# A change to a kernel

A Trainium2 kernel in raw Bass. Each change is traced through the code before it is run; then its result is given, and at the end why.

## The inputs

From the reference program:

~~~python
D_MODEL = 1024
BATCH = 1
SEQ = 1024
DEPTH = 2
RET_HEADS = 4
RET_DK = 128
RET_DV = 256
RET_CHUNK = 128
RET_QK_W = RET_HEADS * RET_DK
RET_V_W = RET_HEADS * RET_DV
DN_HEADS = 8
DN_DK = 128
DN_DV = 128
DN_CHUNK = 64
DN_QK_W = DN_HEADS * DN_DK
DN_V_W = DN_HEADS * DN_DV
CONV_K = 4
CONV_W = 2 * DN_QK_W + DN_V_W
ROPE_BASE = 10000.0
EPS = 1e-6
SPLITS = (RET_QK_W, RET_QK_W, RET_V_W, RET_V_W,
          DN_QK_W, DN_QK_W, DN_V_W, DN_V_W, DN_HEADS, DN_HEADS,
          D_MODEL, D_MODEL)
IN_W = sum(SPLITS)
kernel_name = "hybrid_retention_gated_deltanet_parallel"
_drawn_inputs = setup_inputs
def setup_inputs(seed: int = 0) -> dict:
    key = jax.random.key(seed)
    ks = jax.random.split(key, 12)
    f32 = jnp.float32
    x = jax.random.normal(ks[0], (BATCH, SEQ, D_MODEL), f32)
    norm_gain = 1.0 + 0.02 * jax.random.normal(ks[1], (DEPTH, D_MODEL), f32)
    w_in = jax.random.normal(ks[2], (DEPTH, D_MODEL, IN_W), f32) * D_MODEL ** -0.5
    conv_w = jax.random.normal(ks[3], (DEPTH, CONV_K, CONV_W), f32) * CONV_K ** -0.5
    a_log = jnp.log(jax.random.uniform(ks[4], (DEPTH, DN_HEADS), f32, 1.0, 16.0))
    dt = jnp.exp(jax.random.uniform(ks[5], (DEPTH, DN_HEADS), f32, np.log(1e-3), np.log(1e-1)))
    dt_bias = dt + jnp.log(-jnp.expm1(-dt))
    dn_norm_gain = 1.0 + 0.02 * jax.random.normal(ks[6], (DEPTH, DN_DV), f32)
    w_up_ret = jax.random.normal(ks[7], (DEPTH, RET_V_W, D_MODEL), f32) * RET_V_W ** -0.5
    w_up_dn = jax.random.normal(ks[8], (DEPTH, DN_V_W, D_MODEL), f32) * DN_V_W ** -0.5
    w_out = jax.random.normal(ks[9], (DEPTH, D_MODEL, D_MODEL), f32) * D_MODEL ** -0.5
    final_gain = 1.0 + 0.02 * jax.random.normal(ks[10], (D_MODEL,), f32)
    return {"x": x, "norm_gain": norm_gain, "w_in": w_in, "conv_w": conv_w, "a_log": a_log,
            "dt_bias": dt_bias, "dn_norm_gain": dn_norm_gain, "w_up_ret": w_up_ret,
            "w_up_dn": w_up_dn, "w_out": w_out, "final_gain": final_gain}
def setup_inputs(seed=0):
    import zlib
    import numpy as np
    out = dict(_drawn_inputs(seed))
    spreads = {}
    factors = {'dn_norm_gain': 6.295, 'final_gain': 2.92}
    for name, (base, spread) in spreads.items():
        noise = np.random.default_rng([zlib.crc32(name.encode()), seed]).standard_normal(out[name].shape)
        drawn = base * np.exp(spread * noise) if base else spread * noise
        out[name] = __import__('jax').numpy.asarray(drawn.astype(out[name].dtype))
    for name, factor in factors.items():
        out[name] = (out[name] * factor).astype(out[name].dtype)
    return out
~~~

## The kernel

This version passes the check below. Parts that the changes do not touch are left out, as marked.

~~~python
from contextlib import ExitStack
import numpy as np
import concourse.bass as bass
from concourse import mybir
F32 = mybir.dt.float32
F32R = mybir.dt.float32r
ALU = mybir.AluOpType
ACT = mybir.ActivationFunctionType
P = 128
D_MODEL, SEQ, DEPTH = 1024, 1024, 2
KT = D_MODEL // P
HALF = 512
NHALF = SEQ // HALF
CPH = HALF // P
NCH = SEQ // P
RH, RDV = 4, 256
DH = 8
DK = 128
TAPS = 4
EPS = 1e-6
IN_W = 9232
RQ0, RK0, RV0, RZ0 = 0, 512, 1024, 2048
DQ0, DK0, DV0, DZ0 = 3072, 4096, 5120, 6144
BA0, GR0, GD0 = 7168, 7184, 8208
LEVELS = [2, 4, 8, 16, 32, 64]
BLK_BA, BLK_KVQ0, BLK_HEADS = 0, 2, 5
BLK_UPD = BLK_HEADS + 6 * DH - 3
BLK_RET = BLK_UPD + KT
BLK_UPR = BLK_RET + 6 * RH
BLK_OUT = BLK_UPR + KT
NBLK = BLK_OUT + KT
C_ID, C_UP, C_NEG, C_M1, C_LV, C_ONE = 0, P, 2 * P, 3 * P, 4 * P, 10 * P
C_ALL = 11 * P
ROW_CONV, ROW_NG, ROW_DN, ROW_FG = 0, 96, 104, 105
ROWS = 113
ARENA = 21056
class Signal:
    def __init__(self, handle, per):
        self.sem, self.per = handle, per
    def after(self, t, k):
        return t * self.per + (self.per + k)
# ... lines 42 to 62 left out
def deltanet_schedule(hf, fills):
    s = [("tokens",), 4, ("khat_back",), 2, ("grams",), 3, ("x_first",), 1]
    for n in range(len(LEVELS)):
        s += [("inv_y", n), 1, ("inv_xt", n), 2]
        if n < len(LEVELS) - 1:
            s += [("inv_x", n), 1 + n % 2]
    s += [("w",), 1]
    for c in range(CPH):
        s += [("v_new", c), 1, ("state_out", c), 1]
    s += [3, ("o_back",)]
    steps, left = [], fills
    for x in s:
        if isinstance(x, int):
            x = min(x, left)
            left -= x
            if x:
                steps.append(("fill", x))
        else:
            steps.append(x)
    if left:
        steps.insert(len(steps) - 1, ("fill", left))
    return steps
def build(nc, x, norm_gain, w_in, conv_w, a_log, dt_bias, dn_gain, w_up_ret, w_up_dn, w_out, final_gain,
          masks, rope, ret, out):
    ctx = ExitStack()
    with ctx:
        def sb(name, shape, dt=F32):
            return ctx.enter_context(nc.sbuf_tensor(name, shape, dt))
        def signal(name, per):
            s = Signal(ctx.enter_context(nc.semaphore(name)), per)
            signals.append(s)
            return s
        def plain(name):
            return ctx.enter_context(nc.semaphore(name))
# ... lines 97 to 108 left out
        dngh = sb("dngh", [P, 1])
        negh = sb("negh", [P, 16])
# ... lines 111 to 113 left out
        def bcast4(ap):
            return ap.unsqueeze(1).to_broadcast([P, CPH, P])
        place = {"at": 0}
        def plan():
            place["at"] = 0
# ... lines 119 to 135 left out
        kqv = ar("kqv", [P, 3, SEQ])
        sz = ar("sz", [P, SEQ])
        gate_t = ar("gate_t", [P, 2, HALF])
        sq = ar("sq", [P, 2, HALF])
# ... lines 140 to 142 left out
        nrm = ar("nrm", [P, 4, 8])
        kh, khT, kd, kw, vb = (ar(n, [P, CPH, P]) for n in ("kh", "khT", "kd", "kw", "vb"))
        dec, decb, egc, qd = (ar(n, [P, CPH, P]) for n in ("dec", "decb", "egc", "qd"))
        lT, aT, xT, xx, yy, nw = (ar(n, [P, CPH, P]) for n in ("lT", "aT", "xT", "xx", "yy", "nw"))
        t0 = ar("t0", [P, CPH, P])
        on = ar("on", [P, CPH, P])
# ... lines 149 to 188 left out
        dense_ps = ctx.enter_context(nc.psum_tensor("dense_ps", [P, 2, HALF], F32))
        wk = [ctx.enter_context(nc.psum_tensor(f"work{n}", [P, HALF], F32)) for n in range(6)]
        def chunks(bank):
            return wk[bank][:, :].rearrange("p (c t) -> p c t", c=CPH)
        x_dram = nc.dram_tensor("x_scratch", [KT, P, SEQ], F32)
        gate_dram = nc.dram_tensor("gate_scratch", [2, KT, P, SEQ], F32)
        y_dram = nc.dram_tensor("y_scratch", [KT, P, SEQ], F32)
        row_dram = nc.dram_tensor("row_scratch", [2, DH, SEQ], F32)
# ... lines 197 to 222 left out
        raw_ok = signal("raw_ready", 6)
        conv_s = signal("conv_steps", 24)
        th_ok = signal("tanh_ready", 8)
        kqv_ok = signal("kqv_ready", 6)
# ... lines 227 to 231 left out
        sq_ok = signal("squares_ready", 4)
        tok_ps = signal("tokens_psum", 2)
# ... lines 234 to 240 left out
        lT_ok, aT_ok, l1_ok = signal("lT_ready", 2), signal("attnT_ready", 2), signal("l1_ready", 2)
# ... lines 242 to 247 left out
        osq_ok, og_s, og_p, on_ok = signal("o_squares", 2), signal("o_norm_steps", 8), signal("o_power", 2), signal("o_normed", 2)
        ob_ps, ob_ok = signal("o_back_psum", 2), signal("o_ready", 2)
# ... lines 250 to 271 left out
        def settled(eng):
            eng.sem_inc(waited, 1)
        block = ctx.enter_context(nc.Block())
        def w_src(t, what, col=0):
            return what[t, :, bass.ds(col, P)].rearrange("(k p) n -> p k n", p=P)
# ... lines 277 to 282 left out
            def load_w(g, src, parts=1):
                eng.wait_ge(w_lo_ok.sem, w_lo_ok.after(g, 0))
                settled(eng)
                for a in range(parts):
                    ks = slice(a * KT // parts, (a + 1) * KT // parts)
                    eng.dma_start(w_raw[:, ks, :], src[:, ks, :]).then_inc(w_in_ok.sem, 16)
# ... lines 289 to 378 left out
        def _(eng):
            def turn(bank, blocks, cols_each=P):
                for c, src in enumerate(blocks):
                    mm = eng.transpose(wk[bank][:, c * P:(c + 1) * P], src, ident)
                return mm
# ... lines 384 to 402 left out
            def dense(*a, **kw):
                for _ in dense_pieces(*a, **kw):
                    pass
# ... lines 406 to 416 left out
            def norm_sums(t):
                for k in range(KT):
                    eng.wait_ge(n_sq.sem, n_sq.after(t, k + 1))
                    for b in range(NHALF):
                        mm = eng.matmul(wk[b][:, :], ones, nsq[:, k % 2, b * HALF:(b + 1) * HALF],
                                        start=(k == 0), stop=(k == KT - 1))
                    mm.then_inc(n_ps.sem, 1)
            with eng.Fori(0, DEPTH) as lay:
# ... lines 425 to 451 left out
                def delta_head(h, last):
                    t = eng.snap(l * DH + h)
                    m = eng.snap(n + h * 6)
                    def stream(hf):
                        js = range(3) if hf == 0 else range(0 if last else 3)
                        for j in js:
                            jj = 3 * hf + j
                            yield from dense_pieces(m + BLK_HEADS + jj, (BLK_HEADS + jj) % 2, act_hi, act_lo)
                    for hf in range(NHALF):
                        fills = stream(hf)
                        seg = slice(hf * HALF, (hf + 1) * HALF)
                        def ch(ap, c):
                            return ap[:, hf * HALF + c * P:hf * HALF + (c + 1) * P]
                        for step in deltanet_schedule(hf, 16 * (3 if hf == 0 or not last else 0)):
# ... lines 466 to 468 left out
                                    next(fills)
                            elif what == "tokens":
                                eng.wait_ge(sq_ok.sem, sq_ok.after(t, 2 * hf + 2))
                                eng.wait_ge(ob_ok.sem, ob_ok.after(t, hf))
                                for a in range(2):
                                    for c in range(CPH):
                                        eng.matmul(wk[2][:, CPH * a + c:CPH * a + c + 1],
                                                   sq[:, a, c * P:(c + 1) * P], ones[:, 0:1], start=True, stop=True)
                                turn(0, [ch(kqv[:, 0, :], c) for c in range(CPH)])
                                turn(1, [ch(kqv[:, 2, :], c) for c in range(CPH)]).then_inc(tok_ps.sem, 1)
                            elif what == "khat_back":
                                eng.wait_ge(kh_ok.sem, kh_ok.after(t, hf + 1))
                                turn(3, [kh[:, c, :] for c in range(CPH)]).then_inc(khb_ps.sem, 1)
                            elif what == "grams":
                                eng.wait_ge(khT_ok.sem, khT_ok.after(t, hf + 1))
                                for c in range(CPH):
                                    eng.matmul(wk[4][:, c * P:(c + 1) * P], khT[:, c, :], khT[:, c, :],
                                               start=True, stop=True)
                                for c in range(CPH):
                                    mm = eng.matmul(wk[5][:, c * P:(c + 1) * P], khT[:, c, :],
                                                    ch(kqv[:, 1, :], c), start=True, stop=True)
                                mm.then_inc(gram_ps.sem, 1)
                            elif what in ("x_first", "inv_x"):
# ... lines 492 to 501 left out
                            elif what == "inv_xt":
                                i = step[1]
                                eng.wait_ge(y_ok.sem, y_ok.after(t, 6 * hf + i + 1))
                                for c in range(CPH):
                                    mm = eng.matmul(wk[1][:, c * P:(c + 1) * P], yy[:, c, :], xT[:, c, :],
                                                    start=True, stop=True)
                                mm.then_inc(xt_ps.sem, 1)
# ... lines 509 to 542 left out
                                   .then_inc(o_ps.sem, 1)
                            elif what == "o_back":
                                eng.wait_ge(on_ok.sem, on_ok.after(t, hf + 1))
                                turn(2, [on[:, c, :] for c in range(CPH)]).then_inc(ob_ps.sem, 1)
                        for _ in fills:
                            pass
                with eng.Fori(0, DH - 1) as h:
# ... lines 550 to 560 left out
                        def ch(ap, c):
                            return ap[:, hf * HALF + c * P:hf * HALF + (c + 1) * P]
# ... lines 563 to 611 left out
        def _(eng):
            def norm_squares(t):
                for k in range(KT):
                    eng.wait_ge(xn_ok.sem, xn_ok.after(t * KT, 0))
                    eng.wait_ge(n_ps.sem, n_ps.after(t, k - 1))
                    eng.activation(nsq[:, k % 2, :], o_all[:, k, :], ACT.Square).then_inc(n_sq.sem, 1)
                eng.wait_ge(n_step.sem, n_step.after(t, 2))
                eng.activation(r0, ms, ACT.Ln).then_inc(n_act.sem, 1)
                eng.wait_ge(n_act.sem, n_act.after(t, 1))
                eng.activation(r1, r0, ACT.Exp, scale=-0.5).then_inc(n_act.sem, 1)
            eng.wait_ge(xin_ok, 2 * NCH)
            with eng.Fori(0, DEPTH) as lay:
# ... lines 624 to 650 left out
                def raw_evac(g, t, first, b, buf):
                    eng.wait_ge(dense_ok[b].sem, dense_ok[b].after(g, 1))
                    eng.wait_ge(conv_s.sem, conv_s.after(t, 8 if first == 4 else 0))
                    eng.activation(raw[:, buf, 3 + b * HALF:3 + (b + 1) * HALF], dense_ps[:, b, :], ACT.Copy)\
                       .then_inc(raw_ok.sem, 1)
                    eng.wait_ge(raw_ok.sem, raw_ok.after(t, first + b + 1))
                    eng.sem_inc(dense_free[b].sem, 1)
                def kqv_tanh(t, j, b):
                    i = 2 * j + b
                    eng.wait_ge(conv_s.sem, conv_s.after(t, 4 * (i + 1)))
                    eng.wait_ge(kqv_ok.sem, kqv_ok.after(t, i - 1))
                    eng.wait_ge(sz_ok.sem, sz_ok.after(t, 0))
                    eng.activation(th[:, b, :], acc[:, b, :], ACT.Tanh, scale=0.5).then_inc(th_ok.sem, 1)
                t0r = eng.snap(l * DH)
                for j, buf in ((0, 0), (1, 1), (2, 0)):
                    for b in range(NHALF):
                        raw_evac(n + BLK_KVQ0 + j, t0r, 2 * j, b, buf)
                        kqv_tanh(t0r, j, b)
                def delta_head(h, last):
                    t = eng.snap(l * DH + h)
                    m = eng.snap(n + h * 6)
                    def finish_half(hf, i):
                        j, b = i // 2, i % 2
                        g = m + (BLK_HEADS + 3 * hf + j)
                        if hf == 0:
                            eng.wait_ge(dense_ok[b].sem, dense_ok[b].after(g, 1))
                            if j == 0:
                                eng.wait_ge(sz_ok.sem, sz_ok.after(t, 0))
                                eng.wait_ge(kqv_ok.sem, kqv_ok.after(t, 6))
                                eng.activation(th[:, b, :], dense_ps[:, b, :], ACT.Tanh, scale=0.5)\
                                   .then_inc(th_ok.sem, 1)
                            else:
                                eng.wait_ge(gt_st[b].sem, gt_st[b].after(t, 16 * (j - 1)))
                                eng.activation(gate_t[:, b, :], dense_ps[:, b, :], ACT.Tanh, scale=0.5)\
                                   .then_inc(gt_ok.sem, 1)
                                eng.wait_ge(gt_ok.sem, gt_ok.after(t, 2 * (j - 1) + b + 1))
                                eng.sem_inc(dense_free[b].sem, 1)
                                eng.dma_start(gate_dram[j - 1, bass.ds(h, 1), :, b * HALF:(b + 1) * HALF]
                                              .rearrange("k p t -> p (k t)"), gate_t[:, b, :])\
                                   .then_inc(gt_st[b].sem, 16)
                        else:
                            raw_evac(g, t + 1, 2 * j, b, (0, 1, 0)[j])
                            kqv_tanh(t + 1, j, b)
                    for hf in range(NHALF):
                        seg = slice(hf * HALF, (hf + 1) * HALF)
                        pieces = 0
                        eng.wait_ge(kqv_ok.sem, kqv_ok.after(t, 6))
                        eng.wait_ge(tok_ps.sem, tok_ps.after(t, hf))
                        for a in range(2):
                            eng.activation(sq[:, a, :], kqv[:, a, seg], ACT.Square).then_inc(sq_ok.sem, 1)
                        for step in deltanet_schedule(hf, 16 * (3 if hf == 0 or not last else 0)):
                            what = step[0]
                            if what == "fill":
                                for i in range(pieces // KT, (pieces + step[1]) // KT):
                                    finish_half(hf, i)
                                pieces += step[1]
                            elif what == "tokens":
                                eng.wait_ge(row_in[0].sem, row_in[0].after(t, 16 * hf + 16))
                                eng.wait_ge(st_ok.sem, st_ok.after(t, CPH * hf))
                                eng.wait_ge(qd_ok.sem, qd_ok.after(t, hf))
                                eng.activation(egc.rearrange("p c t -> p (c t)"), gcb, ACT.Exp).then_inc(egc_ok.sem, 1)
                                eng.wait_ge(dif_ok.sem, dif_ok.after(t, 2 * hf + 2))
                                eng.wait_ge(aT_ok.sem, aT_ok.after(t, hf))
                                eng.activation(dec, t0, ACT.Exp).then_inc(dec_ok.sem, 1)
                            elif what == "khat_back":
                                eng.wait_ge(khb_ps.sem, khb_ps.after(t, hf + 1))
                                eng.activation(khT, chunks(3), ACT.Copy).then_inc(khT_ok.sem, 1)
                            elif what in ("x_first", "inv_x"):
                                i = 0 if what == "x_first" else step[1] + 1
                                eng.wait_ge(x_ps.sem, x_ps.after(t, 6 * hf + i + 1))
                                eng.activation(xx, chunks(2), ACT.Copy).then_inc(x_ok.sem, 1)
                            elif what == "w":
                                eng.wait_ge(w_ps.sem, w_ps.after(t, hf + 1))
                                eng.activation(nw, chunks(3), ACT.Copy, scale=-1.0).then_inc(nw_ok.sem, 1)
                            elif what == "state_out" and step[1] == CPH - 1:
                                eng.wait_ge(o_ps.sem, o_ps.after(t, CPH * hf + CPH))
                                eng.wait_ge(l1_ok.sem, l1_ok.after(t, hf + 1))
                                eng.activation(xx, chunks(1), ACT.Square).then_inc(osq_ok.sem, 1)
                with eng.Fori(0, DH - 1) as h:
                    delta_head(h, False)
                delta_head(DH - 1, True)
                def merge_streams(a):
# ... lines 733 to 805 left out
        def _(eng):
            def split_w(g, slot, inc=1):
                eng.wait_ge(w_in_ok.sem, w_in_ok.after(g, 16 * inc))
                eng.wait_ge(dense_ok[1].sem, dense_ok[1].after(g, -1))
                eng.tensor_copy(w_hi[:, slot, :, :], w_raw[:, :, :]).then_inc(w_hi_ok.sem, inc)
# ... lines 811 to 839 left out
            with eng.Fori(0, DEPTH) as lay:
# ... lines 841 to 877 left out
                    eng.wait_ge(b_rowps.sem, b_rowps.after(l, a + 1))
                    eng.tensor_copy(rows8[:, a, 0:HALF], wk[0][0:DH, :])
                    eng.tensor_copy(rows8[:, a, HALF:SEQ], wk[1][0:DH, :]).then_inc(b_rows.sem, 1)
                def conv(t, h, j, b, buf):
                    i = 2 * j + b
                    which = (1, 2, 0)[j]
                    slot = (0, 2, 1)[j]
                    eng.wait_ge(raw_ok.sem, raw_ok.after(t, i + 1))
                    eng.wait_ge(kqv_ok.sem, kqv_ok.after(t, i - 1))
                    for k in range(TAPS):
                        src = raw[:, buf, k + b * HALF:k + (b + 1) * HALF]
                        wcol = cols[:, bass.ds(ROW_CONV + 24 * k + 8 * which + h, 1)]
                        if k == 0:
                            eng.tensor_scalar(acc[:, b, :], src, wcol, None, ALU.mult).then_inc(conv_s.sem, 1)
                        else:
                            eng.wait_ge(conv_s.sem, conv_s.after(t, 4 * i + k))
                            eng.scalar_tensor_tensor(out=acc[:, b, :], in0=src, scalar=wcol, in1=acc[:, b, :],
                                                     op0=ALU.mult, op1=ALU.add).then_inc(conv_s.sem, 1)
                def silu(t, j, b):
                    i = 2 * j + b
                    slot = (0, 2, 1)[j]
                    eng.wait_ge(th_ok.sem, th_ok.after(t, i + 1))
                    if j != 2:
                        eng.wait_ge(tok_ps.sem, tok_ps.after(t, 0))
                    else:
                        eng.wait_ge(gram_ps.sem, gram_ps.after(t, 0))
                        eng.wait_ge(qd_ok.sem, qd_ok.after(t, 0))
                    eng.wait_ge(sq_ok.sem, sq_ok.after(t, 0))
                    eng.scalar_tensor_tensor(out=kqv[:, slot, b * HALF:(b + 1) * HALF], in0=th[:, b, :], scalar=1.0,
                                             in1=acc[:, b, :], op0=ALU.add, op1=ALU.mult).then_inc(kqv_ok.sem, 1)
# ... lines 908 to 914 left out
                def delta_head(h, last):
# ... lines 916 to 922 left out
                    def finish_half(hf, i):
                        j, b = i // 2, i % 2
                        idx = BLK_HEADS + 3 * hf + j
                        if b == 0:
                            split_w(m + idx + 1, (idx + 1) % 2)
                        if hf == 0:
                            if j == 0:
                                eng.wait_ge(th_ok.sem, th_ok.after(t, 6 + b + 1))
                                eng.wait_ge(ob_ok.sem, ob_ok.after(t, 0))
                                eng.scalar_tensor_tensor(out=sz[:, b * HALF:(b + 1) * HALF], in0=th[:, b, :],
                                                         scalar=1.0, in1=dense_ps[:, b, :], op0=ALU.add,
                                                         op1=ALU.mult).then_inc(sz_ok.sem, 1)
                                eng.wait_ge(sz_ok.sem, sz_ok.after(t, b + 1))
                                eng.sem_inc(dense_free[b].sem, 1)
                        else:
                            conv(t + 1, h + 1, j, b, (0, 1, 0)[j])
                            silu(t + 1, j, b)
                    for hf in range(NHALF):
                        cs = slice(CPH * hf, CPH * hf + CPH)
                        pieces = 0
                        def per_token(ap):
                            return ap.unsqueeze(2).to_broadcast([P, CPH, P])
                        for step in deltanet_schedule(hf, 16 * (3 if hf == 0 or not last else 0)):
                            what = step[0]
                            if what == "fill":
                                for i in range(pieces // KT, (pieces + step[1]) // KT):
                                    finish_half(hf, i)
                                pieces += step[1]
                            elif what == "tokens":
                                eng.wait_ge(tok_ps.sem, tok_ps.after(t, hf + 1))
                                eng.tensor_scalar(nrm[:, 0, :], wk[2][:, 0:8], 0.25, EPS, ALU.mult, ALU.add)\
                                   .then_inc(nrm_s.sem, 1)
                                if hf == 0:
                                    eng.wait_ge(hs_ok.sem, hs_ok.after(t, 1))
                                eng.scalar_tensor_tensor(out=vb, in0=chunks(1), scalar=0.5,
                                                         in1=per_token(hs[:, 0, cs]), op0=ALU.mult, op1=ALU.mult)\
                                   .then_inc(vb_ok.sem, 1)
                                eng.wait_ge(nrm_p.sem, nrm_p.after(t, hf + 1))
                                eng.scalar_tensor_tensor(out=kh, in0=chunks(0), scalar=0.5,
                                                         in1=per_token(nrm[:, 1, 0:CPH]), op0=ALU.mult, op1=ALU.mult)\
                                   .then_inc(kh_ok.sem, 1)
                            elif what == "grams":
                                eng.wait_ge(gram_ps.sem, gram_ps.after(t, hf + 1))
                                eng.wait_ge(decb_ok.sem, decb_ok.after(t, hf + 1))
                                eng.tensor_tensor(lT, chunks(4), decb, ALU.mult).then_inc(lT_ok.sem, 1)
                                eng.wait_ge(lT_ok.sem, lT_ok.after(t, hf + 1))
                                eng.tensor_tensor(t0, lT, bcast4(mk[:, C_M1:C_M1 + P]), ALU.mult).then_inc(l1_ok.sem, 1)
                                eng.wait_ge(l1_ok.sem, l1_ok.after(t, hf + 1))
                                eng.tensor_tensor(xT, t0, bcast4(ident), ALU.add).then_inc(xT_ok.sem, 1)
                                eng.tensor_tensor(aT, chunks(5), dec, ALU.mult).then_inc(aT_ok.sem, 1)
                            elif what == "inv_y":
                                i = step[1]
                                eng.wait_ge(y_ps.sem, y_ps.after(t, 6 * hf + i + 1))
# ... lines 976 to 987 left out
                            elif what == "state_out":
# ... lines 989 to 999 left out
                                                             op1=ALU.add).then_inc(st_ok.sem, 1)
                                if c == CPH - 1:
                                    k = 4 * hf
                                    pq = nrm[:, 1, CPH:8]
                                    eng.wait_ge(osq_ok.sem, osq_ok.after(t, hf + 1))
                                    eng.tensor_reduce(og[:, 0, :], xx, mybir.AxisListType.X, ALU.add).then_inc(og_s.sem, 1)
                                    eng.tensor_tensor(og[:, 1, :], pq, pq, ALU.mult).then_inc(og_s.sem, 1)
# ... lines 1007 to 1017 left out
                            elif what == "o_back":
                                eng.wait_ge(ob_ps.sem, ob_ps.after(t, hf + 1))
                                eng.scalar_tensor_tensor(
                                    out=o_all[:, bass.ds(h, 1), hf * HALF:(hf + 1) * HALF].rearrange("p k t -> p (k t)"),
                                    in0=wk[2][:, :], scalar=dngh[:, 0:1], in1=sz[:, hf * HALF:(hf + 1) * HALF],
                                    op0=ALU.mult, op1=ALU.mult).then_inc(ob_ok.sem, 1)
                with eng.Fori(0, DH - 1) as h:
                    delta_head(h, False)
                delta_head(DH - 1, True)
                def merge(a):
# ... lines 1028 to 1153 left out
        def _(eng):
            def split_w(g, slot, inc=1):
                eng.wait_ge(w_hi_ok.sem, w_hi_ok.after(g, inc))
                eng.tensor_tensor(w_lo[:, slot, :, :], w_raw[:, :, :], w_hi[:, slot, :, :].bitcast(F32), ALU.subtract)\
                   .then_inc(w_lo_ok.sem, inc)
            eng.memset(negh[:, :], -0.5).then_inc(pool_set, 1)
            eng.wait_ge(pool_set, 1)
            with eng.Fori(0, DEPTH) as lay:
# ... lines 1162 to 1171 left out
                def delta_head(h, last):
                    t = eng.snap(l * DH + h)
                    m = eng.snap(n + h * 6)
                    for hf in range(NHALF):
                        cs = slice(CPH * hf, CPH * hf + CPH)
                        pieces = 0
                        def per_token(ap):
                            return ap.unsqueeze(2).to_broadcast([P, CPH, P])
                        gcb3 = gcb.rearrange("p (c t) -> p c t", c=CPH)
                        for step in deltanet_schedule(hf, 16 * (3 if hf == 0 or not last else 0)):
                            what = step[0]
                            if what == "fill":
                                for i in range(pieces // KT, (pieces + step[1]) // KT):
                                    if i % 2 == 0:
                                        idx = BLK_HEADS + 3 * hf + i // 2
                                        split_w(m + idx + 1, (idx + 1) % 2)
                                pieces += step[1]
                            elif what == "tokens":
                                eng.wait_ge(row_in[0].sem, row_in[0].after(t, 16 * hf + 16))
                                eng.wait_ge(xT_ok.sem, xT_ok.after(t, 7 * hf - 6))
                                eng.tensor_tensor(t0, gcb3, bcast4(mk[:, C_NEG:C_NEG + P]), ALU.add)\
                                   .then_inc(dif_ok.sem, 1)
                                eng.wait_ge(hs_ok.sem, hs_ok.after(t, 1))
                                eng.wait_ge(dif_ok.sem, dif_ok.after(t, 2 * hf + 1))
                                eng.tensor_tensor(t0, t0, per_token(hs[:, 1, cs]), ALU.subtract)\
                                   .then_inc(dif_ok.sem, 1)
                                eng.wait_ge(nrm_s.sem, nrm_s.after(t, hf + 1))
                                eng.wait_ge(on_ok.sem, on_ok.after(t, hf))
                                eng.tensor_tensor(nrm[:, 1, :], nrm[:, 0, :], negh[:, 0:8], ALU.pow)\
                                   .then_inc(nrm_p.sem, 1)
                                eng.wait_ge(dec_ok.sem, dec_ok.after(t, hf + 1))
                                eng.wait_ge(row_in[1].sem, row_in[1].after(t, 16 * hf + 16))
                                eng.tensor_tensor(decb, dec, beb.rearrange("p (c t) -> p c t", c=CPH), ALU.mult)\
                                   .then_inc(decb_ok.sem, 1)
                                eng.wait_ge(egc_ok.sem, egc_ok.after(t, hf + 1))
                                eng.wait_ge(o_ps.sem, o_ps.after(t, CPH * hf))
                                eng.tensor_tensor(qd, kqv[:, 1, hf * HALF:(hf + 1) * HALF]
                                                  .rearrange("p (c t) -> p c t", c=CPH), egc, ALU.mult)\
                                   .then_inc(qd_ok.sem, 1)
                                eng.wait_ge(kh_ok.sem, kh_ok.after(t, hf + 1))
                                eng.tensor_tensor(kw, kh, per_token(hs[:, 2, cs]), ALU.mult).then_inc(kw_ok.sem, 1)
                                eng.tensor_tensor(kd, kh, per_token(hs[:, 3, cs]), ALU.mult).then_inc(kd_ok.sem, 1)
                            elif what == "state_out" and step[1] == CPH - 1:
                                eng.wait_ge(og_s.sem, og_s.after(t, 4 * hf + 4))
                                eng.tensor_tensor(og[:, 4, :], og[:, 3, :], negh[:, 0:CPH], ALU.pow).then_inc(og_p.sem, 1)
                with eng.Fori(0, DH - 1) as h:
                    delta_head(h, False)
                delta_head(DH - 1, True)
                def merge(a):
# ... lines 1221 to 1246 left out
_INS = ["x", "norm_gain", "w_in", "conv_w", "a_log", "dt_bias", "dn_norm_gain", "w_up_ret", "w_up_dn", "w_out",
        "final_gain"]
def kernel(**inputs):
# ... lines 1250 to 1255 left out
    for name, a in given.items():
        arrays[f"in_{name}"] = a
        args.append(nc.dram_tensor(f"in_{name}", a.shape, mybir.dt.from_np(a.dtype), kind="ExternalInput").ap())
    out = nc.dram_tensor("out_0", [1, SEQ, D_MODEL], F32, kind="ExternalOutput").ap()
# ... lines 1260 to 1263 left out
~~~

## The check

Each version is built for the chip and then run in the instruction-level simulator with its race detector on. The run must end, and the outputs must be finite and agree with the reference within bounds. A version can fail by a data race, a semaphore race, a deadlock, NaN or inf, wrong values, a read of memory that it has not written, or a refusal by the build. The simulator fills memory that was never written with NaN and refuses most reads of bytes that still belong to an earlier tile.

## Change 1, to the kernel above

~~~diff
--- before.py
+++ after.py
@@ -69,7 +69,7 @@
     s += [("w",), 1]
     for c in range(CPH):
         s += [("v_new", c), 1, ("state_out", c), 1]
-    s += [3, ("o_back",)]
+    s += [4, ("o_back",)]
     steps, left = [], fills
     for x in s:
         if isinstance(x, int):
@@ -469,23 +469,22 @@
                                     next(fills)
                             elif what == "tokens":
                                 eng.wait_ge(sq_ok.sem, sq_ok.after(t, 2 * hf + 2))
-                                eng.wait_ge(ob_ok.sem, ob_ok.after(t, hf))
                                 for a in range(2):
                                     for c in range(CPH):
                                         eng.matmul(wk[2][:, CPH * a + c:CPH * a + c + 1],
                                                    sq[:, a, c * P:(c + 1) * P], ones[:, 0:1], start=True, stop=True)
                                 turn(0, [ch(kqv[:, 0, :], c) for c in range(CPH)])
-                                turn(1, [ch(kqv[:, 2, :], c) for c in range(CPH)]).then_inc(tok_ps.sem, 1)
+                                turn(4, [ch(kqv[:, 2, :], c) for c in range(CPH)]).then_inc(tok_ps.sem, 1)
                             elif what == "khat_back":
                                 eng.wait_ge(kh_ok.sem, kh_ok.after(t, hf + 1))
                                 turn(3, [kh[:, c, :] for c in range(CPH)]).then_inc(khb_ps.sem, 1)
                             elif what == "grams":
                                 eng.wait_ge(khT_ok.sem, khT_ok.after(t, hf + 1))
                                 for c in range(CPH):
-                                    eng.matmul(wk[4][:, c * P:(c + 1) * P], khT[:, c, :], khT[:, c, :],
+                                    eng.matmul(wk[5][:, c * P:(c + 1) * P], khT[:, c, :], khT[:, c, :],
                                                start=True, stop=True)
                                 for c in range(CPH):
-                                    mm = eng.matmul(wk[5][:, c * P:(c + 1) * P], khT[:, c, :],
+                                    mm = eng.matmul(wk[4][:, c * P:(c + 1) * P], khT[:, c, :],
                                                     ch(kqv[:, 1, :], c), start=True, stop=True)
                                 mm.then_inc(gram_ps.sem, 1)
                             elif what in ("x_first", "inv_x"):
@@ -502,6 +501,8 @@
                             elif what == "inv_xt":
                                 i = step[1]
                                 eng.wait_ge(y_ok.sem, y_ok.after(t, 6 * hf + i + 1))
+                                if i == 0:
+                                    eng.wait_ge(ob_ok.sem, ob_ok.after(t, hf))
                                 for c in range(CPH):
                                     mm = eng.matmul(wk[1][:, c * P:(c + 1) * P], yy[:, c, :], xT[:, c, :],
                                                     start=True, stop=True)
@@ -543,7 +544,7 @@
                                    .then_inc(o_ps.sem, 1)
                             elif what == "o_back":
                                 eng.wait_ge(on_ok.sem, on_ok.after(t, hf + 1))
-                                turn(2, [on[:, c, :] for c in range(CPH)]).then_inc(ob_ps.sem, 1)
+                                turn(1, [on[:, c, :] for c in range(CPH)]).then_inc(ob_ps.sem, 1)
                         for _ in fills:
                             pass
                 with eng.Fori(0, DH - 1) as h:
@@ -661,11 +662,18 @@
                     eng.wait_ge(kqv_ok.sem, kqv_ok.after(t, i - 1))
                     eng.wait_ge(sz_ok.sem, sz_ok.after(t, 0))
                     eng.activation(th[:, b, :], acc[:, b, :], ACT.Tanh, scale=0.5).then_inc(th_ok.sem, 1)
+                def norm_inputs(t, hf):
+                    eng.wait_ge(kqv_ok.sem, kqv_ok.after(t, 5 + hf))
+                    eng.wait_ge(tok_ps.sem, tok_ps.after(t, hf))
+                    for a in range(2):
+                        eng.activation(sq[:, a, :], kqv[:, a, hf * HALF:(hf + 1) * HALF], ACT.Square)\
+                           .then_inc(sq_ok.sem, 1)
                 t0r = eng.snap(l * DH)
                 for j, buf in ((0, 0), (1, 1), (2, 0)):
                     for b in range(NHALF):
                         raw_evac(n + BLK_KVQ0 + j, t0r, 2 * j, b, buf)
-                        kqv_tanh(t0r, j, b)
+                        if (j, b) != (2, 1):
+                            kqv_tanh(t0r, j, b)
                 def delta_head(h, last):
                     t = eng.snap(l * DH + h)
                     m = eng.snap(n + h * 6)
@@ -690,19 +698,17 @@
                                    .then_inc(gt_st[b].sem, 16)
                         else:
                             raw_evac(g, t + 1, 2 * j, b, (0, 1, 0)[j])
-                            kqv_tanh(t + 1, j, b)
                     for hf in range(NHALF):
-                        seg = slice(hf * HALF, (hf + 1) * HALF)
                         pieces = 0
-                        eng.wait_ge(kqv_ok.sem, kqv_ok.after(t, 6))
-                        eng.wait_ge(tok_ps.sem, tok_ps.after(t, hf))
-                        for a in range(2):
-                            eng.activation(sq[:, a, :], kqv[:, a, seg], ACT.Square).then_inc(sq_ok.sem, 1)
                         for step in deltanet_schedule(hf, 16 * (3 if hf == 0 or not last else 0)):
                             what = step[0]
                             if what == "fill":
                                 for i in range(pieces // KT, (pieces + step[1]) // KT):
                                     finish_half(hf, i)
+                                if hf == 1:
+                                    for i in range((pieces - 4) // KT, (pieces + step[1] - 4) // KT):
+                                        if i >= 0:
+                                            kqv_tanh(t + 1, i // 2, i % 2)
                                 pieces += step[1]
                             elif what == "tokens":
                                 eng.wait_ge(row_in[0].sem, row_in[0].after(t, 16 * hf + 16))
@@ -718,14 +724,22 @@
                             elif what in ("x_first", "inv_x"):
                                 i = 0 if what == "x_first" else step[1] + 1
                                 eng.wait_ge(x_ps.sem, x_ps.after(t, 6 * hf + i + 1))
+                                if i == 0:
+                                    eng.wait_ge(og_s.sem, og_s.after(t, 4 * hf))
                                 eng.activation(xx, chunks(2), ACT.Copy).then_inc(x_ok.sem, 1)
                             elif what == "w":
                                 eng.wait_ge(w_ps.sem, w_ps.after(t, hf + 1))
                                 eng.activation(nw, chunks(3), ACT.Copy, scale=-1.0).then_inc(nw_ok.sem, 1)
                             elif what == "state_out" and step[1] == CPH - 1:
                                 eng.wait_ge(o_ps.sem, o_ps.after(t, CPH * hf + CPH))
-                                eng.wait_ge(l1_ok.sem, l1_ok.after(t, hf + 1))
                                 eng.activation(xx, chunks(1), ACT.Square).then_inc(osq_ok.sem, 1)
+                        if hf == 0:
+                            norm_inputs(t, 1)
+                        elif not last:
+                            norm_inputs(t + 1, 0)
+                            kqv_tanh(t + 1, 2, 1)
+                norm_inputs(t0r, 0)
+                kqv_tanh(t0r, 2, 1)
                 with eng.Fori(0, DH - 1) as h:
                     delta_head(h, False)
                 delta_head(DH - 1, True)
@@ -878,13 +892,14 @@
                     eng.wait_ge(b_rowps.sem, b_rowps.after(l, a + 1))
                     eng.tensor_copy(rows8[:, a, 0:HALF], wk[0][0:DH, :])
                     eng.tensor_copy(rows8[:, a, HALF:SEQ], wk[1][0:DH, :]).then_inc(b_rows.sem, 1)
-                def conv(t, h, j, b, buf):
+                def conv(t, h, j, b, buf, taps=range(TAPS)):
                     i = 2 * j + b
                     which = (1, 2, 0)[j]
                     slot = (0, 2, 1)[j]
-                    eng.wait_ge(raw_ok.sem, raw_ok.after(t, i + 1))
-                    eng.wait_ge(kqv_ok.sem, kqv_ok.after(t, i - 1))
-                    for k in range(TAPS):
+                    if 0 in taps:
+                        eng.wait_ge(raw_ok.sem, raw_ok.after(t, i + 1))
+                        eng.wait_ge(kqv_ok.sem, kqv_ok.after(t, i - 1))
+                    for k in taps:
                         src = raw[:, buf, k + b * HALF:k + (b + 1) * HALF]
                         wcol = cols[:, bass.ds(ROW_CONV + 24 * k + 8 * which + h, 1)]
                         if k == 0:
@@ -893,6 +908,8 @@
                             eng.wait_ge(conv_s.sem, conv_s.after(t, 4 * i + k))
                             eng.scalar_tensor_tensor(out=acc[:, b, :], in0=src, scalar=wcol, in1=acc[:, b, :],
                                                      op0=ALU.mult, op1=ALU.add).then_inc(conv_s.sem, 1)
+                def conv_ops(t, h, j, b, buf):
+                    return [lambda k=k: conv(t, h, j, b, buf, (k,)) for k in range(TAPS)]
                 def silu(t, j, b):
                     i = 2 * j + b
                     slot = (0, 2, 1)[j]
@@ -923,10 +940,15 @@
                     def finish_half(hf, i):
                         j, b = i // 2, i % 2
                         idx = BLK_HEADS + 3 * hf + j
+                        later = []
+                        if hf == 0 and j == 0:
+                            later.append(lambda: z_silu(b))
+                        if hf == 1:
+                            later += conv_ops(t + 1, h + 1, j, b, (0, 1, 0)[j])
                         if b == 0:
-                            split_w(m + idx + 1, (idx + 1) % 2)
-                        if hf == 0:
-                            if j == 0:
+                            later.append(lambda: split_w(m + idx + 1, (idx + 1) % 2))
+                        return later
+                    def z_silu(b):
                                 eng.wait_ge(th_ok.sem, th_ok.after(t, 6 + b + 1))
                                 eng.wait_ge(ob_ok.sem, ob_ok.after(t, 0))
                                 eng.scalar_tensor_tensor(out=sz[:, b * HALF:(b + 1) * HALF], in0=th[:, b, :],
@@ -934,42 +956,44 @@
                                                          op1=ALU.mult).then_inc(sz_ok.sem, 1)
                                 eng.wait_ge(sz_ok.sem, sz_ok.after(t, b + 1))
                                 eng.sem_inc(dense_free[b].sem, 1)
-                        else:
-                            conv(t + 1, h + 1, j, b, (0, 1, 0)[j])
-                            silu(t + 1, j, b)
                     for hf in range(NHALF):
                         cs = slice(CPH * hf, CPH * hf + CPH)
-                        pieces = 0
+                        pieces, later = 0, []
                         def per_token(ap):
                             return ap.unsqueeze(2).to_broadcast([P, CPH, P])
                         for step in deltanet_schedule(hf, 16 * (3 if hf == 0 or not last else 0)):
                             what = step[0]
                             if what == "fill":
                                 for i in range(pieces // KT, (pieces + step[1]) // KT):
-                                    finish_half(hf, i)
+                                    later += finish_half(hf, i)
+                                if hf == 1:
+                                    for i in range((pieces - 4) // KT, (pieces + step[1] - 4) // KT):
+                                        if i >= 0:
+                                            later.append(lambda i=i: silu(t + 1, i // 2, i % 2))
                                 pieces += step[1]
+                                continue
                             elif what == "tokens":
                                 eng.wait_ge(tok_ps.sem, tok_ps.after(t, hf + 1))
-                                eng.tensor_scalar(nrm[:, 0, :], wk[2][:, 0:8], 0.25, EPS, ALU.mult, ALU.add)\
+                                eng.tensor_scalar(nrm[:, 2 * hf, :], wk[2][:, 0:8], 0.25, EPS, ALU.mult, ALU.add)\
                                    .then_inc(nrm_s.sem, 1)
                                 if hf == 0:
                                     eng.wait_ge(hs_ok.sem, hs_ok.after(t, 1))
-                                eng.scalar_tensor_tensor(out=vb, in0=chunks(1), scalar=0.5,
+                                eng.scalar_tensor_tensor(out=vb, in0=chunks(4), scalar=0.5,
                                                          in1=per_token(hs[:, 0, cs]), op0=ALU.mult, op1=ALU.mult)\
                                    .then_inc(vb_ok.sem, 1)
                                 eng.wait_ge(nrm_p.sem, nrm_p.after(t, hf + 1))
                                 eng.scalar_tensor_tensor(out=kh, in0=chunks(0), scalar=0.5,
-                                                         in1=per_token(nrm[:, 1, 0:CPH]), op0=ALU.mult, op1=ALU.mult)\
+                                                         in1=per_token(nrm[:, 2 * hf + 1, 0:CPH]), op0=ALU.mult, op1=ALU.mult)\
                                    .then_inc(kh_ok.sem, 1)
                             elif what == "grams":
                                 eng.wait_ge(gram_ps.sem, gram_ps.after(t, hf + 1))
                                 eng.wait_ge(decb_ok.sem, decb_ok.after(t, hf + 1))
-                                eng.tensor_tensor(lT, chunks(4), decb, ALU.mult).then_inc(lT_ok.sem, 1)
+                                eng.tensor_tensor(lT, chunks(5), decb, ALU.mult).then_inc(lT_ok.sem, 1)
                                 eng.wait_ge(lT_ok.sem, lT_ok.after(t, hf + 1))
                                 eng.tensor_tensor(t0, lT, bcast4(mk[:, C_M1:C_M1 + P]), ALU.mult).then_inc(l1_ok.sem, 1)
                                 eng.wait_ge(l1_ok.sem, l1_ok.after(t, hf + 1))
                                 eng.tensor_tensor(xT, t0, bcast4(ident), ALU.add).then_inc(xT_ok.sem, 1)
-                                eng.tensor_tensor(aT, chunks(5), dec, ALU.mult).then_inc(aT_ok.sem, 1)
+                                eng.tensor_tensor(aT, chunks(4), dec, ALU.mult).then_inc(aT_ok.sem, 1)
                             elif what == "inv_y":
                                 i = step[1]
                                 eng.wait_ge(y_ps.sem, y_ps.after(t, 6 * hf + i + 1))
@@ -1000,7 +1024,7 @@
                                                              op1=ALU.add).then_inc(st_ok.sem, 1)
                                 if c == CPH - 1:
                                     k = 4 * hf
-                                    pq = nrm[:, 1, CPH:8]
+                                    pq = nrm[:, 2 * hf + 1, CPH:8]
                                     eng.wait_ge(osq_ok.sem, osq_ok.after(t, hf + 1))
                                     eng.tensor_reduce(og[:, 0, :], xx, mybir.AxisListType.X, ALU.add).then_inc(og_s.sem, 1)
                                     eng.tensor_tensor(og[:, 1, :], pq, pq, ALU.mult).then_inc(og_s.sem, 1)
@@ -1019,8 +1043,15 @@
                                 eng.wait_ge(ob_ps.sem, ob_ps.after(t, hf + 1))
                                 eng.scalar_tensor_tensor(
                                     out=o_all[:, bass.ds(h, 1), hf * HALF:(hf + 1) * HALF].rearrange("p k t -> p (k t)"),
-                                    in0=wk[2][:, :], scalar=dngh[:, 0:1], in1=sz[:, hf * HALF:(hf + 1) * HALF],
+                                    in0=wk[1][:, :], scalar=dngh[:, 0:1], in1=sz[:, hf * HALF:(hf + 1) * HALF],
                                     op0=ALU.mult, op1=ALU.mult).then_inc(ob_ok.sem, 1)
+                            for _ in range(2 if what in ("inv_x", "x_first") else 1):
+                                if later:
+                                    later.pop(0)()
+                        while later:
+                            later.pop(0)()
+                        if hf == 1 and not last:
+                            silu(t + 1, 2, 1)
                 with eng.Fori(0, DH - 1) as h:
                     delta_head(h, False)
                 delta_head(DH - 1, True)
@@ -1197,7 +1228,7 @@
                                    .then_inc(dif_ok.sem, 1)
                                 eng.wait_ge(nrm_s.sem, nrm_s.after(t, hf + 1))
                                 eng.wait_ge(on_ok.sem, on_ok.after(t, hf))
-                                eng.tensor_tensor(nrm[:, 1, :], nrm[:, 0, :], negh[:, 0:8], ALU.pow)\
+                                eng.tensor_tensor(nrm[:, 2 * hf + 1, :], nrm[:, 2 * hf, :], negh[:, 0:8], ALU.pow)\
                                    .then_inc(nrm_p.sem, 1)
                                 eng.wait_ge(dec_ok.sem, dec_ok.after(t, hf + 1))
                                 eng.wait_ge(row_in[1].sem, row_in[1].after(t, 16 * hf + 16))
~~~

### Trace

1. Hunks in order.
- Schedule: the closing fill goes from 3 to 4.
- Tensor queue: `tokens` loses its `ob_ok` wait; the v transpose moves from `wk[1]` to `wk[4]`; the two grams swap `wk[4]` and `wk[5]`; `inv_xt` 0 gains the `ob_ok` wait; `o_back` moves from `wk[2]` to `wk[1]`.
- Scalar queue: `norm_inputs` replaces the squares at the head of each half; `kqv_tanh` runs four pieces late, and (2,1) after the squares; `x_first` waits on `og_s`; the `l1_ok` wait goes.
- Vector queue: `conv` is cut into taps; taps, `z_silu`, `split_w` and `silu` go into `later`; `nrm` rows become `2*hf` and `2*hf+1`; banks are renamed.
- Pool queue: `nrm` rows follow.

2. Does the fill total still match 48? 4+2+3+1 = 10; the levels give 4+5+4+5+4+3 = 25; `w` 1; chunks 8; closing 4. The sum is 48 and `left` is 0, where the old code had 47 plus one inserted before `o_back`. The Tensor, Scalar, Vector and Pool queues call the same function. For the last head with hf=1 the fill is 0, so no step touches t+1.

3. Can deferred taps and tanh wait on each other? Pieces in hf=1 reach 9 before `x_first`, and `later` gets conv0 (4) and the split. `x_first` pops taps 0 and 1, `inv_y` 0 tap 2, `inv_xt` 0 tap 3. Tanh 0 sits at the fill 11→13, after that. `inv_x` 0 pops the split and silu 0.

4. Middle trip: conv1 enters at 17; `inv_x` 1 pops taps 0 and 1, `inv_y` 2 tap 2, `inv_xt` 2 tap 3. Scalar meets tanh 1 at 20, before `inv_xt` 2, and waits `conv_s.after(t+1, 8)`. Vector needs `xt_ps` at `inv_xt` 2, which Tensor gives after `y_ok`; that needs nothing Scalar holds back. Tanh 2 at 28 needs the tap popped at `inv_y` 4; its x copy is the earlier `inv_x` 3. Tanh 3 at 36 needs the tap at `v_new` 0, and `nw_ok` was given at `w`. No cycle there.

5. Last trip: at 40 conv4 and a split enter, and `v_new` 2 to `state_out` 3 pop the four taps. Tanh 4 is at 44, after Scalar's Square. At 48 conv5 enters. `o_back` pops the split; the drain runs silu 4 and conv5, then `silu(t + 1, 2, 1)`. Scalar has done `raw_evac` 5 before `norm_inputs(t + 1, 0)`, whose `kqv_ok` 5 comes from silu 4. Its tanh (2,1) then feeds silu 5. This closes.

6. Are `acc`, `th` and `raw` reused too early? Tap 0 of conv i waits `kqv_ok.after(t, i - 1)`, so silu i-2 must be done. In Vector order silu 0 precedes conv2, silu 1 precedes conv3, silu 2 precedes conv4 and silu 3 precedes conv5, so the wait cannot block on its own queue either. `kqv_tanh` waits for the same count before `th`. `raw_evac` with first 4 waits for 8 steps. Each tap past 0 keeps its `conv_s` wait.

7. Do late splits starve the dense stream? In hf=1 the split from piece 9 runs at `inv_x` 0, before Tensor needs the next block at piece 17. The one from 24 runs at `inv_xt` 4, needed past 32. The one from 40 runs after `o_back`, needed in the next head's first fill. In hf=0 `x_first` pops `z_silu(0)` and the split, and `inv_x` 1 pops `z_silu(1)`, before block 1's half 1 needs `dense_free[1]`. The lambdas in `finish_half` bind that call's own j, b and idx; the one in the loop has `i=i`.

8. Do early squares see complete data? `norm_inputs(t, 0)` reads first halves of slots 0 and 1, made by silu 0 and silu 4; count 5 covers both. Tokens also read slot 2's first half, silu 2. Silu 5 writes the second half of slot 1, disjoint. `norm_inputs(t, 1)` waits for 6. Overwriting `sq` waits `tok_ps.after(t, hf)`, the preceding tokens. `silu` for t+1 waits `sq_ok.after(t+1, 0)`, all four squares of t. The prologue's conv and silu calls are left out, but order 0 to 5 fits the counts.

9. Bank 1: `o_back` writes `wk[1]` after `on_ok`, which follows the Square through `osq_ok`. Vector reads it and raises `ob_ok`. The next printed write to `wk[1]` is `inv_xt` 0, now behind `ob_ok.after(t, hf)`; tokens no longer write it. The Trainium skill requires two engines to be kept apart by bank and quadrant, and this wait does so.

10. Banks 2 and 4 without the tokens wait: Tensor has already passed `o_back`, which waited `on_ok`, late in Vector's `state_out` 3. The skill describes Vector as strict FIFO, and the norm chain waits on its own steps. Earlier readers of banks 2 and 4 are therefore behind it. Grams write `wk[4]` after `khT_ok`, whose chain runs through `kh_ok`, issued after the `vb` read. `wk[2]` is rewritten by `x_first` after the `nrm` read on that same chain. The banks of `v_new` and the state update are not printed; the same `on_ok` chain would cover them.

11. SBUF reuse formerly covered by that wait: `xx` is read by `tensor_reduce`, and `x_first` now waits `og_s.after(t, 4 * hf)`, all steps of the previous half. `vb`, `xT` and `yy` are read by Tensor ahead of the next tokens. `kh` is read by Pool for `kw` and `kd`; their consumers in `delta_head` are partly left out. `on` is read before `ob_ps`. For the dropped `l1_ok`, the Square still follows `o_ps`, which depends on the inverse built from `t0`.

12. `nrm` has four rows and the indices reach 3. Row `2*hf` is written by Vector and read by Pool behind `nrm_s`; row `2*hf+1` is read behind `nrm_p` and later as `pq`. Pool keeps `on_ok.after(t, hf)`. Fresh rows are written before use.

13. After the last head `wk[1]` has a pending Vector read; the next phase's writes are left out. Those phases consume `o_all`, which comes from the same instruction, so an ordering is plausible but not printed.

14. Weighing: no cycle, stale read or unordered bank access follows from the printed lines. The riskiest new access is the `o_back` read of `wk[1]` against the next half's writes, closed by the `ob_ok` wait at `inv_xt` 0. The residual risk lies in unprinted bank users. The forecast is a pass.

Verdict before the run: it passes the check (chance of passing: 84 in 100).

### Result

The version deadlocked.

~~~text
DeadlockException: Deadlock detected!
simulate(): machine quiescent with 16 timeline(s) still parked — deadlock:
  Core 0: PL waits for DVE, DVE waits for PL.
  The program has branches, so an instruction said to be still to come may never run.
  Core 0: PL is stuck at I-8187 (TensorTensor, kernel.py:1188): w_hi_ready (Sem117) is 12 and must be >= 13. DVE I-5704 (TensorCopy, kernel.py:824) adds 2 on each pass of its loop, and DVE is stuck in that loop at I-6468; 42 more instructions would add to it.
  Core 0: DVE is stuck at I-6468 (TensorScalarPtr, kernel.py:1037): o_power (Sem184) is 3 and must be >= 4. PL I-8149 (TensorTensor, kernel.py:1247) adds 1 on each pas
~~~

## Trying a fix

The message, cut after its o_power line, has Pool waiting for `w_hi_ready` 13 over 12, Vector for `o_power` 4 over 3. The latter is `after(0, 2)`: head 0, hf=1. In hf=1 the fill 39→40 makes Pool run `split_w` at once, before `state_out` 3. Vector now queues that split behind four taps; `v_new` 2 to `state_out` 3 pop those, so `o_back` would pop it. Inside `state_out` 3 Vector needs the `pow` behind Pool's blocked split. The deferring `later.append(lambda: split_w(...))` set this off. Pool's i=4 split must follow its `og_p` increment. In hf=0 no taps intervene and `v_new` 2 pops it; the splits at 8 and 24 run earlier. Moving Pool's split leaves the tap and tanh order alone, unlike moving Vector's.

~~~diff
--- before.py
+++ after.py
@@ -1214,5 +1214,5 @@
                             if what == "fill":
                                 for i in range(pieces // KT, (pieces + step[1]) // KT):
-                                    if i % 2 == 0:
+                                    if i % 2 == 0 and (hf, i) != (1, 4):
                                         idx = BLK_HEADS + 3 * hf + i // 2
                                         split_w(m + idx + 1, (idx + 1) % 2)
@@ -1246,4 +1246,6 @@
                                 eng.wait_ge(og_s.sem, og_s.after(t, 4 * hf + 4))
                                 eng.tensor_tensor(og[:, 4, :], og[:, 3, :], negh[:, 0:CPH], ALU.pow).then_inc(og_p.sem, 1)
+                                if hf == 1 and not last:
+                                    split_w(m + BLK_HEADS + 6, (BLK_HEADS + 6) % 2)
                 with eng.Fori(0, DH - 1) as h:
                     delta_head(h, False)
~~~

Pool raises `og_p` first, so Vector can finish `state_out` 3, reach `o_back` and issue the high half that Pool then awaits. Block `m + BLK_HEADS + 6` is the one skipped, once per head that is not last, so counts stay equal. Tensor first needs it in the next head's fill. The new risk is a load queue held by the later `w_lo_ok`, in left-out lines, or a race that the deadlock hid in unprinted bank users. Both weigh less than the closed cycle. Chance of passing: 82 in 100.

The patched version passed the check.

The run confirms that moving Pool's split of block `m + 11`, in each head but the last, behind the power removes the deadlock and that no second fault shows in the check; the patched version was not run on a chip. The patch cures the fault and keeps the deferred Vector work. It gives up Pool's earlier place for that split. "Pool's i=4 split must follow its `og_p` increment" is too strict: popping Vector's split before `state_out 3` would also break this cycle.

## Why change 1 failed

Each queue executes its waits in program order; this comes from the code and the message. Before the change, both queues called `split_w` at the same fill, Vector through `finish_half`, so the high part was issued before either queue reached the step of the power. Since neither missing increment can ever be issued, a chip would hang too (not run).

The trace in hindsight. Step 7 is where the check fell short: "The one from 40 runs after `o_back`, needed in the next head's first fill." It tested the late split only against Tensor's need. Pool's `split_w` also waits for the high part.

Step 5 had the correct pop order, but ended "This closes" without setting Pool's order beside it. The printed Pool branch shows split first and power later. Tensor's `o_back` waits for `on_ok`, the end of the normalisation that takes the power. That was enough to suspect the cycle, although the Vector wait on `og_p` is left out.

Step 14's "no cycle" falls with these. The fill total in step 2 and the piece numbers in steps 3 to 5 recount correctly. The patched version leaves Vector's order as step 5 gives it and changes Pool's alone.

To carry over. When work on one in-order queue is deferred, list every queue that waits on its semaphore. Check that none blocks there ahead of something the deferring queue needs before the new position.
